# A change to a kernel

A Trainium2 kernel in raw Bass. Each change is traced through the code before it is run; then its result is given, and at the end why.

## The inputs

From the reference program:

~~~python
D_MODEL = 1024
BATCH = 1
SEQ = 256
DEPTH = 2
CHUNK = 64
N_EVEN = (DEPTH + 1) // 2
N_ODD = DEPTH // 2
EPS = 1e-6
ADA_SCALE = 0.5
MIX_WIDTH = D_MODEL
POOL_WIDTH = MIX_WIDTH // 2
POOL_WINDOWS = (2, 4, 8, 16)
N_POOL = len(POOL_WINDOWS)
POOL_GROUP = POOL_WIDTH // N_POOL
S5_WIDTH = MIX_WIDTH - POOL_WIDTH
S5_GROUP = 16
S5_GROUPS = S5_WIDTH // S5_GROUP
S5_STATE = 64
S5_DT_MIN = 1e-3
S5_DT_MAX = 1e-1
M2_INNER = 2 * D_MODEL
M2_HEADDIM = 64
M2_HEADS = M2_INNER // M2_HEADDIM
M2_GROUPS = 8
M2_HPG = M2_HEADS // M2_GROUPS
M2_STATE = 128
M2_CONV = 4
M2_BC = M2_GROUPS * M2_STATE
M2_CONV_DIM = M2_INNER + 2 * M2_BC
M2_PROJ = M2_INNER + M2_CONV_DIM + M2_HEADS
M2_DT_MIN = 1e-3
M2_DT_MAX = 1e-1
FFN_HIDDEN = 2816
N_EXPERTS = 8
TOP_K = 2
EXPERT_HIDDEN = 3584
kernel_name = "hybrid_pool_s5_ssd_moe_streaming_trunk"
~~~

The reference program's inputs, by name, type and shape:

~~~text
x: float32 [1, 256, 1024]
c: float32 [1, 1024]
ada_w: float32 [2, 1024, 6144]
ada_b: float32 [2, 6144]
norm_g: float32 [2, 4, 1024]
mix_w_in: float32 [1, 1024, 1024]
pool_w: float32 [1, 4, 128, 128]
pool_scale: float32 [1, 512]
s5_lam_re: float32 [1, 32, 64]
s5_lam_im: float32 [1, 32, 64]
s5_log_step: float32 [1, 32]
s5_b_re: float32 [1, 32, 64, 16]
s5_b_im: float32 [1, 32, 64, 16]
s5_c_re: float32 [1, 32, 16, 64]
s5_c_im: float32 [1, 32, 16, 64]
s5_d: float32 [1, 512]
s5_w_glu: float32 [1, 512, 512]
mix_w_out: float32 [1, 1024, 1024]
ffn_w_gate: float32 [1, 1024, 2816]
ffn_w_up: float32 [1, 1024, 2816]
ffn_w_down: float32 [1, 2816, 1024]
m2_w_in: float32 [1, 1024, 6176]
m2_conv_w: float32 [1, 4, 4096]
m2_conv_b: float32 [1, 4096]
m2_dt_bias: float32 [1, 32]
m2_a_log: float32 [1, 32]
m2_d: float32 [1, 32]
m2_norm_g: float32 [1, 2048]
m2_w_out: float32 [1, 2048, 1024]
moe_w_router: float32 [1, 1024, 8]
moe_b_router: float32 [1, 8]
moe_w_gate: float32 [1, 8, 1024, 3584]
moe_w_up: float32 [1, 8, 1024, 3584]
moe_w_down: float32 [1, 8, 3584, 1024]
~~~

## The kernel

This version passes the check below. Parts that the changes do not touch are left out, as marked.

~~~python
from contextlib import ExitStack
import concourse.bass as bass
from concourse import mybir
ALU = mybir.AluOpType
ACT = mybir.ActivationFunctionType
AX = mybir.AxisListType
F32 = mybir.dt.float32
I32 = mybir.dt.int32
P = 128
D = 1024
KC = D // P
TOK = 256
NB = TOK // P
EPS = 1e-6
HALF = 512
NADA = 6 * D // HALF
# ... lines 17 to 24 left out
RING = 7
# ... lines 26 to 35 left out
def plan():
    tiles = []
    def put(kind, n, slot):
        tiles.append((kind, n, slot))
    head = [("ada0", n) for n in range(4)] + [("mixin", 1), ("mixin", 0)]
    head += [("ada0", n) for n in range(4, NADA)] + [("glu", 0), ("mixout", 0), ("mixout", 1)]
# ... lines 42 to 57 stand in the diff
    for n, (kind, i) in enumerate(l1):
        put(kind, i, (n - len(l1)) % L1_SLOTS)
    return tiles
TILES = plan()
NTILES = len(TILES)
AT = {(kind, n): i for i, (kind, n, _) in enumerate(TILES)}
ADA = [AT[f"ada{i // NADA}", i % NADA] for i in range(2 * NADA)]
LAST_SLOT6 = max(i for i, t in enumerate(TILES) if t[2] == 6)
MOE0 = NTILES + 1
FILL, LAST_USER = [], []
_fills, _user = [0] * RING, [None] * RING
for _i, (_k, _n, _s) in enumerate(TILES):
    _fills[_s] += 1
    FILL.append(_fills[_s])
    LAST_USER.append(_user[_s])
# ... lines 73 to 78 left out
ORDER.append(("d", 3, 1))
# ... lines 80 to 86 left out
def hybrid_trunk(nc, a, out):
    with ExitStack() as ctx:
# ... lines 89 to 92 left out
        ps = [ctx.enter_context(nc.psum_tensor(f"bank{i}", [P, HALF], F32)) for i in range(8)]
        ring = sb("ring", [P, RING, TILE])
        x = sb("x", [P, NB, D])
        ident = sb("ident", [P, P])
        tri = sb("tri", [P, P])
        after = sb("after", [P, P])
        ones = sb("ones", [P, P])
        slot_iota = sb("slot_iota", [P, P])
        earlier = sb("earlier", [P, NE, NE])
        cols = sb("cols", [P, 3, P])
        mod = sb("mod", [P, 2, 6, KC])
        mod_flat = mod[:, :, :, :].rearrange("p l v k -> p (l v k)")
        modraw = sb("modraw", [P, 2, 4])
        cT = sb("cT", [P, KC, 32])
# ... lines 107 to 121 left out
        def area(at, *shape):
            n = 1
            for s in shape:
                n *= s
            assert at + n <= ARENA, (at, n)
            v = arena[:, at:at + n]
            if len(shape) == 1:
                return v
            names = "abcd"[:len(shape)]
            return v.rearrange(f"p ({' '.join(names)}) -> p {' '.join(names)}",
                               **{k: s for k, s in zip(names, shape)})
        def slot(s, *shape):
            n = 1
            for k in shape:
                n *= k
            names = "abcd"[:len(shape)]
            return ring[:, s, 0:n].rearrange(f"p ({' '.join(names)}) -> p {' '.join(names)}",
                                             **{k: v for k, v in zip(names, shape)})
# ... lines 140 to 146 left out
        lam_re, lam_im = cols[:, 0, 96:112], cols[:, 0, 112:128]
        C_PSCALE, C_S5D, C_M2G, C_CONVB, C_C = 64, 68, 72, 88, 120
        def norm_col(layer, i):
            at = (layer * 4 + i) * KC
            return cols[:, 1, at:at + KC]
        tables = ring[:, 4:6, :].rearrange("p k (q t) -> p k q t", q=NQ)
        bt = slot(6, NQ, 2, P)
        rows = slot(3, 3, P)
# ... lines 155 to 161 left out
        u_tok = area(10240, NB, HALF)
        uT = area(11264, 4, TOK)
        ys = area(12288, 4, TOK)
# ... lines 165 to 171 stand in the diff
        xn = area(14336, NB, D)
        junk_sq = area(16384, 4, HALF)
        sqrt_table = sb("sqrt_table", [P, 4])
# ... lines 175 to 187 left out
        bc = slot(6, 2, NG, TOK)
# ... lines 189 to 191 left out
        dmin = area(13312, 2, HALF)
        mix = area(14336, 2, HALF)
# ... lines 194 to 213 left out
        sg = area(15360, 2, HALF)
        actT = area(16384, 2, 2, 4, P)
        y_sb = area(18432, D)
        hT2 = area(16384, KC, TOK)
        tmp2 = area(4096, NB, D)
        junk_acc = area(6144, NB, D)
        DT, DA, ECS, TOEND, TMP0, TMP1 = range(6)
# ... lines 221 to 227 stand in the diff
            sq_done rg_ready root_in root_done xroot_done out_mm x_ready dve_step             f_mm f_silu f_act
            dt_mm dt_pre dt_exp dt_ln a_exp da_ready cs_mm cs_exp ncs_ready
            xbc_mm conv_done silu_done xs_turned xs_ready b_turned1 btok_ready z_mm z_silu
# ... lines 231 to 234 left out
            last_scaled last_root final stored tile_used""".split()
        s = {n: sem(n) for n in names}
        ring_full = [sem(f"ring_full{i}") for i in range(RING)]
# ... lines 238 to 241 left out
            def inc(self, ins, name):
                ins.then_inc(s[name], 1)
                self.n[name] = self.n.get(name, 0) + 1
            def then(self, ins, name):
                self.inc(ins, name)
                self.eng.wait_ge(s[name], self.n[name])
# ... lines 248 to 272 left out
        def first_counts(eng, name):
            eng.wait_ge(s["cnt_ready"], 1)
            for primed in PRIMED[name]:
                eng.sem_inc(s[primed], 1)
# ... lines 277 to 292 left out
        def _(sp):
            def part(w, n, total):
                return w_cols(w, n * HALF, min(HALF, total - n * HALF)), KC, min(HALF, total - n * HALF)
            def down(n):
# ... lines 297 to 322 left out
            for i, (kind, n, sl) in enumerate(TILES):
                src, k, w = sources[kind](n)
                if LAST_USER[i] is not None:
                    sp.wait_ge(s["tile_used"], LAST_USER[i] + 1)
# ... lines 327 to 333 left out
                sp.dma_start(slot(sl, k, w), src).then_inc(ring_full[sl], 16)
# ... lines 335 to 350 left out
            def load_expert(e, k):
                for what, t, m in ORDER:
                    for h in range(m):
                        j = FIRST[what, t] + h
                        sp.wait_ge(s["tile_used"], k * ITEM + (MOE0 + j - RING + 1))
# ... lines 356 to 364 left out
                        sp.dma_start(dst, src.rearrange("e p k n -> p (e k) n")).then_inc(ring_full[j % RING], 16)
# ... lines 366 to 382 left out
        def _(pool):
# ... lines 384 to 402 left out
            for i, win in enumerate(POOL_WINDOWS):
# ... lines 404 to 409 left out
                pool.wait_ge(s["inv_ready"], 1)
                pool.wait_ge(s["inv_tail"], 4)
                c.then(g.tensor_tensor(b, b, inv_cnt[:, i:i + 1].broadcast_to([P, NB, TOK]), ALU.mult), "band_ready")
            for b in range(NB):
                v = band[:, :, b, b * P:(b + 1) * P]
                c.then(g.tensor_tensor(v, v, ident[:, :].unsqueeze(1).broadcast_to([P, 4, P]), ALU.subtract), "band_ready")
            pool.wait_ge(s["tab_sin"], 2)
            for q in range(NQ):
# ... lines 418 to 426 left out
                c.inc(g.tensor_tensor(qq[:, q % 2, 0, 0], qq[:, q % 2, 0, 0], qq[:, q % 2, 1, 1], ALU.add), "re_ready")
# ... lines 428 to 455 left out
        def _(act):
# ... lines 457 to 463 left out
                load(b_raw[:, i], a[n][0].rearrange("(q g) n h -> (g n) q h", g=2), "s5_in")
            def ada(i):
# ... lines 466 to 472 stand in the diff
                        act.wait_ge(s["x_ready"], 2 * n - 1 + b)
                    c.then(f((xn if n else xn0)[:, b], x[:, b], ACT.Square, accum_out=stat[:, b:b + 1]), "sq_done")
# ... lines 475 to 484 left out
            def hT_high(n, n_mod, shift, dst=hT):
                act.wait_ge(s["turned"], n)
                act.wait_ge(s["gs_ready"], n)
                act.wait_ge(s["mod_ready"], n_mod)
                for kc in range(KC // 2, KC):
                    c.inc(f(dst[:, kc], bank(kc // 2, 2, TOK)[:, kc % 2], ACT.Identity, bias=shift[:, kc:kc + 1],
                            scale=gs[:, kc:kc + 1]), "hT_high")
            def grow_rows(n, dst, base=4):
                act.wait_ge(s["grow_mm"], n)
                for h in range(2):
                    c.inc(f(dst[:, HALF * h:HALF * h + HALF], ps[base + h][:, :], ACT.Copy), "grow_ready")
# ... lines 496 to 499 left out
            c.inc(f(cT[:, :, 0], cols[:, 1, C_C:C_C + KC], ACT.Silu), "c_ready")
# ... lines 501 to 506 left out
            for i in range(4):
                ada(i)
            hT_high(1, 4, mod[:, 0, 0])
# ... lines 510 to 518 left out
            for i in range(8):
                act.wait_ge(s["b_turned"], i + 1)
                c.inc(f(bt[:, 2 * i:2 * i + 2], bank(6 + i % 2, 2, 2, P), ACT.Copy), "bt_ready")
            act.wait_ge(s["band_ready"], 6)
            for h in range(2):
                act.wait_ge(s["u_mm"], h + 1)
                c.inc(f(uT[:, 2 * h:2 * h + 2], bank(4 + h, 2, TOK), ACT.Copy), "u_ready")
            act.wait_ge(s["c_turned"], 1)
            act.wait_ge(s["ct_zero"], 1)
            for h in range(2):
                for j in range(4):
                    at = 32 * j + 16 * h
                    for i in range(2):
                        src = bank(i, 4, P)[64 * h:64 * h + 64, :, at:at + 16]
                        dst = ct[64 * h:64 * h + 64, j:NQ:4, i, at:at + 16]
                        c.inc(f(dst, src, ACT.Copy), "ct_ready")
            table_sines(1)
            def pool_to_sbuf(i):
                act.wait_ge(s["pool_mm"], i + 1)
                c.inc(f(pool_in[:, i % 2], ps[i % 2][:, 0:TOK], ACT.Copy), "pool_in_ready")
            def pool_scaled(i):
                act.wait_ge(s["pool_out_mm"], i + 1)
                c.inc(f(yT[:, i], ps[i % 2][:, TOK:HALF], ACT.Copy,
                        scale=cols[:, 1, C_PSCALE + i:C_PSCALE + i + 1]), "pool_out")
# ... lines 543 to 545 left out
            for q in range(NQ):
                if q < 2:
                    act.wait_ge(s["u_mm"], 3 + q)
                    act.wait_ge(s["bx_ready"], 8)
                    c.inc(f(u_tok[:, q], ps[q][:, :], ACT.Copy), "u_ready")
# ... lines 551 to 554 left out
                if q in ADA_AT:
                    ada(ADA_AT[q])
# ... lines 557 to 560 left out
                act.wait_ge(s["glu_mm"], m + 1)
                c.inc(f(uT[:, m], ps[m][:, 0:TOK], ACT.Sigmoid), "glu_sig")
            act.wait_ge(s["ada_turned"], NADA)
# ... lines 564 to 572 stand in the diff
                    n = 4 * t + j
                    act.wait_ge(s["f_mm"], 2 * n + 1)
# ... lines 575 to 589 stand in the diff
            c.then(f(hd[:, TMP0], hd[:, TMP0], ACT.Exp), "dt_exp")
            c.inc(f(hd[:, TMP0], hd[:, TMP0], ACT.Ln, bias=1.0), "dt_ln")
            def xs_copy(m):
                act.wait_ge(s["xs_turned"], 2 * m + 2)
                c.inc(f(xs[:, :, 2 * P * m:2 * P * (m + 1)], bank(4 + m % 2, NB, 2 * P), ACT.Copy), "xs_ready")
            for n in range(32):
# ... lines 596 to 600 left out
                else:
                    if n == 16:
                        act.wait_ge(s["tile_used"], LAST_SLOT6 + 1)
# ... lines 604 to 610 left out
                if n in (21, 25):
                    h = (n - 21) // 4
                    act.wait_ge(s["b_turned1"], 4 * h + 4)
                    c.inc(f(btok[:, 4 * h:4 * h + 4], bank(4 + h, 4, P), ACT.Copy), "btok_ready")
            for n in range(NB * NG):
                act.wait_ge(s["dec_min"], n + 1)
                c.inc(f(dmin[:, n % 2], dmin[:, n % 2], ACT.Exp), "dec_exp")
                if n % 2:
# ... lines 619 to 621 left out
                    c.inc(f(zs[:, b, HALF * sl:HALF * sl + HALF], ps[6 + zi % 2][:, :], ACT.Silu), "z_silu")
                if 1 <= n <= NG:
                    act.wait_ge(s["st_mm"], n)
                    c.inc(f(st[:, n - 1], ps[4][:, TOK * ((n - 1) % 2):TOK * ((n - 1) % 2) + TOK], ACT.Copy), "st_ready")
            act.wait_ge(s["y_ready"], NB * NG)
            for m in range(1, 8, 2):
                act.wait_ge(s["y_turned"], m + 1)
                for n in (2 * m, 2 * m + 1):
                    c.inc(f(yT1[:, n], bank(m % 4, 2, TOK)[:, n % 2], ACT.Copy,
                            scale=cols[:, 1, C_M2G + n:C_M2G + n + 1]), "yT1_b")
            for b in range(NB):
                c.then(f(junk_y, zs[:, b], ACT.Square, accum_out=stat[:, 12 + b:13 + b]), "sq_done")
            c.inc(f(stat[:, 14:16], stat[:, 12:14], ACT.Sqrt, bias=eps[:, 0:1], scale=1.0 / INNER), "root_done")
            grow_rows(3, grow1, 0)
# ... lines 636 to 642 stand in the diff
            def item(g, k, nb, m):
                def to_hidden(t):
                    past(act, "e_turned", k * 4 + t + 1)
                    for b, w in enumerate(bank_columns(nb, m, WIDTHS[t])):
                        ins = f(actT[:, t % 2, b, 0:w // P], bank(6 + b, w // P, P), ACT.Copy)
                    ins.then_inc(s["actT_ready"], 1)
                for t in range(4):
                    act.wait_ge(s["tile_used"], k * ITEM + (MOE0 + DONE["g", t]))
# ... lines 651 to 657 left out
                act.wait_ge(s["tile_used"], k * ITEM + (MOE0 + ITEM))
                for dst, src in output_parts(nb, m, 0):
                    ins = f(dst, src, ACT.Copy)
# ... lines 661 to 674 left out
        def _(dve):
            c = Counted(dve)
            v = nc.vector
            tt, ts, stt = v.tensor_tensor, v.tensor_scalar, v.scalar_tensor_tensor
# ... lines 679 to 681 left out
            def mods(i):
                dve.wait_ge(s["ada_turned"], i + 1)
                m = modraw[:, i % 2]
                c.then(v.tensor_reduce(m, bank(7, 4, 4, 32)[:, :, :, 0], AX.X, ALU.add), step)
# ... lines 686 to 691 stand in the diff
                    c.then(v.reciprocal(rst[:, b:b + 1], stat[:, 2 + b:3 + b]), step)
                    c.inc(ts((xn if n > 1 else xn0)[:, b], x[:, b], rst[:, b:b + 1], None, ALU.mult), "xn_ready")
            def scale_cols(n, n_mod, scale, g):
                dve.wait_ge(s["mod_ready"], n_mod)
                if n > 1:
                    dve.wait_ge(s["hT_high"], 4 * (n - 1))
                c.then(stt(gs[:, :], scale, 1.0, g, ALU.add, ALU.mult), "gs_ready")
            def hT_low(n, shift, dst=hT):
                dve.wait_ge(s["turned"], n)
                for kc in range(KC // 2):
                    c.inc(ts(dst[:, kc], bank(kc // 2, 2, TOK)[:, kc % 2], gs[:, kc:kc + 1], shift[:, kc:kc + 1],
                             ALU.mult, ALU.add), "hT_low")
            def gate_cols(n, gate, g):
                dve.wait_ge(s["mod_ready"], c.n["mod_ready"])
                if n > 1:
                    dve.wait_ge(s["grow_mm"], n - 1)
                c.inc(tt(gg[:, :], gate, g, ALU.mult), "gg_ready")
            def residual(n, n_sq, n_root, rows_, base=0, prescaled=False):
                dve.wait_ge(s["grow_ready"], 2 * n)
                for k, i in enumerate(OUT_ORDER[n - 1]):
                    dve.wait_ge(s["sq_done"], n_sq - 3 + k)
                    if k == 3:
                        c.inc(tt(stat[:, 8:10], stat[:, 4:8:2], stat[:, 5:8:2], ALU.add), "root_in")
                    at = slice(HALF * (i % 2), HALF * (i % 2) + HALF)
# ... lines 716 to 722 left out
                for b in range(NB):
                    c.inc(stt(x[:, b], tmp[:, b], rst[:, 2 + b:3 + b], x[:, b], ALU.mult, ALU.add), "x_ready")
                dve.wait_ge(s["x_ready"], 2 * n)
            c.inc(v.memset(cT[:, :, :], 0.0), "cT_zero")
            c.inc(v.memset(eps[:, :], EPS), "cT_zero")
            dve.wait_ge(s["rows_turned"], 1)
            c.then(v.tensor_copy(cols[:, :, :], bank(0, 3, P)), "cols_ready")
            c.then(ts(prm[:, LR], lam_re, -1e-4, None, ALU.min), step)
            dve.wait_ge(s["t_iota"], 1)
            for i, win in enumerate(POOL_WINDOWS):
                c.inc(ts(inv_cnt[:, i, 0:16], t_row[:, 0:16], 1.0, float(win), ALU.add, ALU.min), step)
            dve.wait_ge(s[step], c.n[step])
            c.inc(v.reciprocal(inv_cnt[:, :, 0:16], inv_cnt[:, :, 0:16]), "inv_ready")
# ... lines 736 to 791 left out
            def skip(m):
                dve.wait_ge(s["y_mm"], 4 * m + 4)
                c.inc(stt(ys[:, m], uT[:, m], cols[:, 1, C_S5D + m:C_S5D + m + 1], ps[4 + m % 2][:, 0:TOK],
                          ALU.mult, ALU.add), "yskip")
# ... lines 796 to 801 left out
            for q in range(NQ):
# ... lines 803 to 810 left out
                c.inc(tt(t[:, 0, 0], t[:, 0, 0], t[:, 1, 1], ALU.add), step)
# ... lines 812 to 814 left out
                for k in range(2):
                    c.inc(v.tensor_tensor_scan(zz[:, q % 2, k], prm[:, MAG, q:q + 1].broadcast_to([P, TOK]), t[:, k, 0],
                                               0.0, ALU.mult, ALU.add), "z_ready")
                if q:
                    states(q - 1)
                if q - 1 in ADA_AT:
                    mods(ADA_AT[q - 1])
# ... lines 822 to 826 left out
            gate_cols(1, mod[:, 0, 2], norm_col(0, 1))
            for m in range(4):
                dve.wait_ge(s["glu_sig"], m + 1)
# ... lines 830 to 836 stand in the diff
            for t in range(6):
                for j in range(2 if t == 5 else 4):
                    n = 4 * t + j
                    if j == 0 and t >= 2:
                        dve.wait_ge(s["tile_used"], AT["down", t - 2] + 1)
# ... lines 842 to 857 stand in the diff
            dt_bias = bro[:, 0:HEADS].unsqueeze(1).broadcast_to([P, NB, HEADS])
            c.then(tt(hd[:, DA], bank(6, NB, HEADS), dt_bias, ALU.add), step)
            c.inc(stt(hd[:, TMP0], hd[:, DA], -1.0, hd[:, DA], ALU.mult, ALU.min), "dt_pre")
            c.inc(ts(hd[:, DT], hd[:, DA], 0.0, None, ALU.max), step)
# ... lines 862 to 864 left out
            c.then(tt(hd[:, DT], hd[:, DT], hd[:, TMP0], ALU.add), step)
            c.then(stt(hd[:, DA], hd[:, DT], -1.0, hd[:, TMP1, 0:1].broadcast_to([P, NB, HEADS]), ALU.mult, ALU.mult),
                   "da_ready")
            for n in range(32):
# ... lines 869 to 872 left out
                def tap(k):
                    return cols[:, 2, 32 * k + n:32 * k + n + 1]
                c.then(ts(y, p[:, 0:TOK], tap(3), cols[:, 1, C_CONVB + n:C_CONVB + n + 1], ALU.mult, ALU.add), step)
                for k in (2, 1):
                    c.then(stt(y[:, 3 - k:TOK], p[:, 0:TOK - 3 + k], tap(k), y[:, 3 - k:TOK], ALU.mult, ALU.add), step)
                c.inc(stt(y[:, 3:TOK], p[:, 0:TOK - 3], tap(0), y[:, 3:TOK], ALU.mult, ALU.add), "conv_done")
# ... lines 879 to 892 left out
            def gated(n):
# ... lines 894 to 898 left out
                if blk:
                    c.then(tt(o.rearrange("p (j c) -> p j c", j=4), bk[:, TOK:HALF].rearrange("p (j c) -> p j c", j=4),
                              hd[:, ECS, 1, 4 * grp:4 * grp + 4].unsqueeze(2).broadcast_to([P, 4, 64]), ALU.mult), step)
                    c.then(tt(o, o, xd[:, n % 2], ALU.add), step)
                    c.then(tt(o, o, bk[:, 0:TOK], ALU.add), step)
                else:
                    c.then(tt(o, bk[:, 0:TOK], xd[:, n % 2], ALU.add), step)
# ... lines 906 to 909 left out
            c.then(ts(hd[:, NCS], bank(6, 8, NB, HEADS)[:, 2], -1.0, None, ALU.mult), "ncs_ready")
            for n in range(NB * NG):
# ... lines 912 to 917 left out
                for j in range(4):
                    at = 4 * grp + j
                    ins = ts(dmin[:, n % 2, P * j:P * j + P], ps[n % 2][:, P * j:P * j + P],
                             hd[:, NCS, blk, at:at + 1], 0.0, ALU.add, ALU.min)
# ... lines 922 to 930 left out
            for m in range(0, 8, 2):
                dve.wait_ge(s["y_turned"], m + 1)
                for n in (2 * m, 2 * m + 1):
                    c.inc(ts(yT1[:, n], bank(m % 4, 2, TOK)[:, n % 2], cols[:, 1, C_M2G + n:C_M2G + n + 1], None, ALU.mult),
                          "yT1_a")
            root(3)
# ... lines 937 to 943 stand in the diff
            dve.wait_ge(s["logit_mm"], 1)
            r_bias = bro[:, 3 * HEADS:3 * HEADS + NE].unsqueeze(1).broadcast_to([P, NB, NE])
            c.then(tt(rt[:, LOGIT], bank(4, NB, NE), r_bias, ALU.add), step)
# ... lines 947 to 954 left out
            c.then(tt(gt_, gt_, eq_, ALU.add), step)
            c.then(v.tensor_reduce(rt[:, RANK], gt_, AX.X, ALU.add), step)
            c.then(ts(rt[:, SEL], rt[:, RANK], 2.0, None, ALU.is_lt), "mask_ready")
            dve.wait_ge(s["rt_exp"], 1)
            c.then(tt(rt[:, GATE], rt[:, EXPS], rt[:, SEL], ALU.mult), step)
            c.then(v.tensor_reduce(rst[:, 8:10], rt[:, GATE], AX.X, ALU.add), step)
# ... lines 961 to 963 left out
            c.then(stt(rt[:, POS], bank(1, NB, NE), 999.0, rt[:, SEL], ALU.add, ALU.mult), step)
            dve.wait_ge(s["slots_zero"], 1)
            for p in range(2):
                by_expert = slots_of[:, p].rearrange("p e b i -> p i b e")
                c.inc(ts(by_expert[:, 0], rt[:, POS], -1000.0 - P * p, None, ALU.add), step)
# ... lines 969 to 971 left out
            c.inc(ts(cnt_f[:, 0:NE], total, 1.0, None, ALU.max), step)
            c.then(ts(cnt_f[:, NE:2 * NE], total, -float(P), None, ALU.add), step)
# ... lines 974 to 976 left out
            def build_hot(n):
# ... lines 978 to 980 left out
                for b in range(NB):
                    pos, gate, rms = (slots[:, b, i:i + 1] for i in range(3))
                    ts(hot[:, b], slot_iota[:, :], pos, rms, ALU.is_equal, ALU.mult)
                    ins = ts(hotg[:, b], slot_iota[:, :], pos, gate, ALU.is_equal, ALU.mult)
                ins.then_inc(s["hot_ready"], 1)
            def take_tokens(n, used):
                dve.wait_ge(s["tile_used"], used)
                for kc in range(KC):
                    if kc % 4 == 0:
# ... lines 990 to 997 left out
            def products(k, nb, m, t):
                dve.wait_ge(s["tile_used"], k * ITEM + (MOE0 + DONE["u", t]))
# ... lines 1000 to 1003 left out
            def take_outputs(k, nb, m):
                dve.wait_ge(s["tile_used"], k * ITEM + (MOE0 + ITEM))
# ... lines 1006 to 1008 left out
            def add_outputs(k):
                past(dve, "acc_done", k * 4)
                for i in range(4):
                    o = acc[:, i // 2, HALF * (i % 2):HALF * (i % 2) + HALF]
                    past(dve, "scat_mm", k * 4 + i + 1)
                    tt(o, o, ps[SCATTER[i]][:, :], ALU.add).then_inc(s["acc_done"], 1)
# ... lines 1015 to 1052 left out
            for b in range(NB):
                c.inc(stt(x[:, b], tmp2[:, b], rst[:, 2 + b:3 + b], x[:, b], ALU.mult, ALU.add), "final")
        @block.tensor
        def _(pe):
            mm, turn = nc.tensor.matmul, nc.tensor.transpose
            def arrived(i):
                pe.wait_ge(ring_full[TILES[i][2]], 16 * FILL[i])
                return TILES[i][2]
            def chain(out_, pairs, **kw):
                for i, (l, r) in enumerate(pairs):
                    ins = mm(out_, l, r, start=i == 0, stop=i == len(pairs) - 1, **kw)
                return ins
            def stay_warm(n, bk):
                for _ in range(n):
                    mm(ps[bk][:, 0:P], ident[:, :], ident[:, :], start=True, stop=True)
            def first_chain(out_, pairs, n):
                for i, kc in enumerate((0, 4, 1, 5, 2, 6, 3, 7)):
                    pe.wait_ge(s["hT_high" if kc >= 4 else "hT_low"], 4 * (n - 1) + kc % 4 + 1)
                    l, r = pairs[kc]
                    ins = mm(out_, l, r, start=i == 0, stop=i == KC - 1)
                return ins
            def ada_mm(i):
                if i:
                    pe.wait_ge(s["ada_copied"], i)
                w = slot(arrived(ADA[i]), KC, HALF)
                for half in range(2):
                    for j in range(4):
                        kc = 2 * j + half
                        ins = mm(ps[6][32 * j:32 * j + 32, :], cT[:, kc, :], w[:, kc, :], start=half == 0, stop=half == 1)
                ins.then_inc(s["tile_used"], 1)
            def ada_turn(i):
                pe.wait_ge(s["ada_copied"], i + 1)
# ... lines 1085 to 1091 stand in the diff
                    pe.wait_ge(s["xn_ready"], 2 * (n - 1) + b + 1)
                    for kc in range(KC):
                        ins = turn(ps[kc // 2][:, TOK * (kc % 2) + P * b:TOK * (kc % 2) + P * b + P],
                                   (xn if n > 1 else xn0)[:, b, P * kc:P * kc + P], ident[:, :])
                ins.then_inc(s["turned"], 1)
            def row_products(col, base):
                for kc in range(KC):
                    ins = mm(ps[base + kc // 4][:, P * (kc % 4):P * (kc % 4) + P], col[:, kc:kc + 1].broadcast_to([P, P]),
                             ident[:, :], start=True, stop=True)
# ... lines 1101 to 1104 left out
            for i in range(3):
                ins = turn(ps[0][:, P * i:P * i + P], rows[:, i, :], ident[:, :])
# ... lines 1107 to 1109 left out
            for i in range(3):
                ada_mm(i)
                ada_turn(i)
                stay_warm(WARM_ADA, 5)
            ada_mm(3)
            pe.wait_ge(s["cols_ready"], 1)
            turn_x(1)
            ada_turn(3)
            w = slot(arrived(AT["mixin", 1]), KC, HALF)
            for m in range(4):
                pairs = [(w[:, kc, P * m:P * m + P], hT[:, kc]) for kc in range(KC)]
                dst = ps[4 + m // 2][:, TOK * (m % 2):TOK * (m % 2) + TOK]
                ins = chain(dst, pairs) if m else first_chain(dst, pairs, 1)
                if m % 2:
                    ins.then_inc(s["u_mm"], 1)
                    if m == 1:
                        pe.wait_ge(s["mod_ready"], 4)
                        pe.wait_ge(s["bx_ready"], 8)
                    for i in range(2 * m - 2, 2 * m + 2):
                        if i >= 2:
                            pe.wait_ge(s["bt_ready"], i - 1)
                        for k in range(4):
                            ins = turn(ps[6 + i % 2][:, P * k:P * k + P], bx[:, k % 2, 2 * i + k // 2], ident[:, :])
                        ins.then_inc(s["b_turned"], 1)
            pe.wait_ge(s["u_mm"], 2)
            pe.sem_inc(s["tile_used"], 1)
# ... lines 1136 to 1141 left out
            def mixin_pool(b):
# ... lines 1143 to 1145 left out
                chain(ps[b][:, :], [(hT[:, kc, P * b:P * b + P], w[:, kc]) for kc in range(KC)]).then_inc(s["u_mm"], 1)
                if b:
                    pe.wait_ge(s["u_mm"], 4)
                    pe.sem_inc(s["tile_used"], 1)
            def pool_windows(i):
                if i == 0:
                    pe.wait_ge(s["u_ready"], 4)
                    pe.wait_ge(s["band_ready"], 6)
# ... lines 1154 to 1158 left out
            def pool_products(i):
                pe.wait_ge(s["pool_in_ready"], i + 1)
                chain(ps[i % 2][:, TOK:HALF], [(pw[:, i], pool_in[:, i % 2])]).then_inc(s["pool_out_mm"], 1)
# ... lines 1162 to 1173 left out
            def s5_in(q):
                if q >= 2:
                    pe.wait_ge(s["bu_used"], 2 * (q - 1))
                for k in range(2):
                    ins = mm(ps[2 + q % 2][:, TOK * k:TOK * k + TOK], bt[:, q, k], uT[:, q // 4], start=True, stop=True)
                ins.then_inc(s["bu_mm"], 1)
            s5_in(0)
            for q in range(NQ):
                if q + 1 < NQ:
                    s5_in(q + 1)
                if q - 1 in ADA_AT:
                    ada_turn(ADA_AT[q - 1])
# ... lines 1186 to 1193 left out
                if q in ADA_AT:
                    ada_mm(ADA_AT[q])
# ... lines 1196 to 1200 left out
            w = slot(arrived(AT["glu", 0]), 4, HALF)
# ... lines 1202 to 1209 left out
            for h in range(2):
                i = AT["mixout", h]
                w = slot(arrived(i), KC, HALF)
                if h == 0:
                    pe.sem_inc(s["tile_used"], 1)
                for b in range(NB):
                    chain(ps[2 * b + h][:, :], [(yT[:, kc, P * b:P * b + P], w[:, kc]) for kc in range(KC)])\
# ... lines 1217 to 1225 stand in the diff
            def ffn_down(t):
                n = 2 if t == 5 else 4
                w = slot(arrived(AT["down", t]), n, D)
                pe.wait_ge(s["f_act"], 4 * t + n)
                for i in range(4):
                    b, h = i // 2, i % 2
                    for j in range(n):
                        ins = mm(ps[i][:, :], act_f[:, t % 2, j, P * b:P * b + P], w[:, j, HALF * h:HALF * h + HALF],
# ... lines 1234 to 1236 left out
                if t < 5:
                    ins.then_inc(s["tile_used"], 1)
                else:
                    pe.wait_ge(s["out_mm"], 8)
                    pe.sem_inc(s["tile_used"], 1)
            for t in range(6):
                n_f = 2 if t == 5 else 4
                g, u = AT["gate", t], AT["up", t]
                wg = slot(arrived(g), KC, P * n_f)
                wu = slot(arrived(u), KC, P * n_f)
                for j in range(n_f):
                    n = 4 * t + j
                    for k, w in enumerate((wg, wu)):
                        if n:
                            pe.wait_ge(s["f_act" if k else "f_silu"], n)
# ... lines 1252 to 1278 stand in the diff
                    m = n // 2
                    if n % 2 == 0 and m >= 2:
                        pe.wait_ge(s["xs_ready"], m - 1)
                    for b in range(NB):
                        at = TOK * b + P * (n % 2)
                        ins = turn(ps[4 + m % 2][:, at:at + P], xsT[:, n % 2, P * b:P * b + P], ident[:, :])
                    ins.then_inc(s["xs_turned"], 1)
                else:
# ... lines 1287 to 1289 left out
                    turn(ps[4 + g // 4][:, P * (g % 4):P * (g % 4) + P], bc[:, 0, g, 0:P], ident[:, :])\
                        .then_inc(s["b_turned1"], 1)
            pe.wait_ge(s["grow_ready"], 4)
            for n in range(32):
                i = AT["xbc", n // 4]
                if n % 4 == 0:
                    w = slot(arrived(i), KC, HALF)
                if n >= 4:
                    pe.wait_ge(s["conv_done"], n - 3)
                pairs = [(w[:, kc, P * (n % 4):P * (n % 4) + P], hT[:, kc]) for kc in range(KC)]
                if n == 0:
                    pe.wait_ge(s["hT_low"], 10)
                ins = chain(ps[n % 4][:, 0:TOK], pairs) if n else first_chain(ps[0][:, 0:TOK], pairs, 3)
# ... lines 1303 to 1309 stand in the diff
                    ins.then_inc(s["dt_mm"], 1)
                if n % 4 == 3:
                    pe.wait_ge(s["xbc_mm"], n + 1)
                    pe.sem_inc(s["tile_used"], 1)
                if 2 <= n < 26:
                    turn_conv(n - 2)
                if n == 4:
                    pe.wait_ge(s["consts"], 10)
                    pe.wait_ge(s["da_ready"], 1)
                    for k, m in enumerate((tri, after)):
                        for b in range(NB):
# ... lines 1321 to 1327 stand in the diff
                if n % 2 == 0:
                    if zi >= 2:
                        pe.wait_ge(s["z_silu"], zi - 1)
                    if zi < 4:
                        arrived(AT["z", sl])
                w = slot(TILES[AT["z", sl]][2], KC, HALF)
                for kc in range(4 * (n % 2), 4 * (n % 2) + 4):
                    ins = mm(ps[6 + zi % 2][:, :], hT[:, kc, P * b:P * b + P], w[:, kc], start=kc == 0, stop=kc == KC - 1)
                if n % 2:
                    ins.then_inc(s["z_mm"], 1)
                    if b == 1:
                        pe.wait_ge(s["z_mm"], zi + 1)
                        pe.sem_inc(s["tile_used"], 1)
            def y_products(n):
# ... lines 1342 to 1347 left out
                for j in range(4):
                    ins = mm(bk[:, 64 * j:64 * j + 64], mix[:, n % 2, P * j:P * j + P], xdt[:, n % 2, 64 * j:64 * j + 64],
                             start=True, stop=True)
                if blk:
                    pe.wait_ge(s["st_ready"], grp + 1)
                    ins = mm(bk[:, TOK:HALF], bc[:, 1, grp, P:TOK], st[:, grp], start=True, stop=True)
                ins.then_inc(s["y1_mm"], 1)
                if blk == 0:
# ... lines 1356 to 1358 left out
                    mm(ps[4][:, TOK * (n % 2):TOK * (n % 2) + TOK], btok[:, grp], xw[:, n % 2], start=True, stop=True)\
# ... lines 1360 to 1364 left out
            for n in range(NB * NG):
# ... lines 1366 to 1370 left out
                for j in range(4):
                    ins = mm(dec[:, j], da[:, j:j + 1].broadcast_to([P, P]), tri[:, :], start=True, stop=True)
# ... lines 1373 to 1398 left out
            for t in range(4):
# ... lines 1400 to 1415 left out
                if t < 3:
                    ins.then_inc(s["tile_used"], 1)
                else:
                    pe.wait_ge(s["out_mm"], 12)
                    pe.sem_inc(s["tile_used"], 2)
# ... lines 1421 to 1427 left out
            pe.wait_ge(s["hT_high"], 16)
# ... lines 1429 to 1437 left out
            chain(ps[1][:, 2 * NE:3 * NE], [(ones[:, :], sel[:, 0]), (ones[:, :], sel[:, 1])]).then_inc(s["pos_mm"], 1)
# ... lines 1439 to 1452 left out
            def scatter(k, gates):
                past(pe, "y_low", k + 1)
                past(pe, "y_high", k + 1)
                for i in range(4):
                    mm(ps[SCATTER[i]][:, :], gates[:, P * (i // 2):P * (i // 2) + P],
                       y_sb[:, HALF * (i % 2):HALF * (i % 2) + HALF], start=True, stop=True).then_inc(s["scat_mm"], 1)
            def expert(g, k, nb, m, after_gate, after_turns):
                fill = [k * 48 + 16 * FILLS0[i] for i in range(RING)]
                parts, per = P // m, 64 // m
                def expert_tile(what, t, h):
                    j = FIRST[what, t] + h
                    pe.wait_ge(ring_full[j % RING], fill[j % RING] + 16 * (j // RING + 1))
                    return j % RING
                def hidden(what, t, base):
# ... lines 1467 to 1469 left out
                    for half in range(n_tiles):
# ... lines 1471 to 1477 left out
                        ins.then_inc(s["tile_used"], 1)
# ... lines 1479 to 1487 left out
                def output(t):
# ... lines 1489 to 1495 left out
                    for row in range(parts * n):
# ... lines 1497 to 1506 left out
                        if row % 4 == 3:
                            ins.then_inc(s["tile_used"], 1)
# ... lines 1509 to 1562 left out
~~~

## The check

Each version is built for the chip and then run in the instruction-level simulator with its race detector on. The run must end, and the outputs must be finite and agree with the reference within bounds. A version can fail by a data race, a semaphore race, a deadlock, NaN or inf, wrong values, a read of memory that it has not written, or a refusal by the build. The simulator fills memory that was never written with NaN and refuses most reads of bytes that still belong to an earlier tile. The race detector takes semaphore waits and drains, with what follows from them, as order. Queue order serves between TensorE's matmuls and transposes, except in the row-tile case below; on another engine it does not order a compute instruction's write after an earlier compute instruction's read, whatever the distance. It also counts as data races, when nothing orders them, two engines on one PSUM bank and 32-partition quadrant, reads included; two matmuls from different row tiles of one tiling mode into one bank and quadrant; and two Pool instructions in which different Q7 cores both read or both write the same 16 partitions, the cores being counted from each operand's start partition. A wait on an engine's compute instruction covers its earlier compute instructions. Most reads of SBUF or PSUM bytes last written under another tensor's name are refused, padding included.

## Change 1, to the kernel above

~~~diff
--- before.py
+++ after.py
@@ -42,16 +42,13 @@
     for n, (kind, i) in enumerate(head):
         put(kind, i, n % S5_SLOTS)
     ada = [("ada1", n) for n in range(NADA)]
-    ffn = ada[:2]
+    ffn = []
     for t in range(6):
-        ffn += [("gate", t), ("up", t)]
-        if t < 4:
-            ffn.append(ada[2 * t + 2])
+        ffn += [("gate", t), ("up", t), ada[2 * t]]
         if t:
             ffn.append(("down", t - 1))
-        if t < 4:
-            ffn.append(ada[2 * t + 3])
-    ffn += [("down", 5)] + ada[10:]
+        ffn.append(ada[2 * t + 1])
+    ffn.append(("down", 5))
     for n, (kind, i) in enumerate(ffn):
         put(kind, i, (n + 4) % RING)
     l1 = [("xbc", n) for n in range(8)] + [("z", n) for n in range(4)] + [("m2out", n) for n in range(4)]
@@ -165,7 +162,8 @@
         b_raw, bb = area(10240, 2, NQ, 16), area(10752, 2, NQ, 16)
         c_raw = area(12288, 2, 4, P)
         grow = area(13312, D)
-        modparts = area(13312, HALF), area(18944, HALF)
+        modpart = area(13312, HALF)
+        modsum = area(8192, 2, HALF)
         temps = area(14336, 2, 2, 2, TOK)
         zz = area(16384, 2, 2, TOK)
         qq = area(17408, 2, 2, 2, TOK)
@@ -221,7 +219,7 @@
         NCS = TMP0
         LOGIT, EXPS, SEL, GATE, POS, RANK = range(6)
         names = """small_in x_in step_in s5_in c_in pw_in l1_in consts t_iota rows_turned cols_ready cT_zero c_ready
-            ada_copied ada_turned mod_ready inv_ready band_ready
+            ada_copied ada_turned ada_summed ada_columns mod_ready inv_ready band_ready
             step_exp step_ready mag_ready inv_tail turn_ready turn_sin tab_ready tab_sin bx_zero bx_ready b_turned bt_ready c_turned ct_zero ct_ready
             xn_ready turned hT_low hT_high gs_ready u_mm u_ready pool_mm pool_in_ready pool_out_mm pool_out
             bu_mm bu_used z_ready q_ready re_ready im_ready y_mm yskip ys_ready glu_mm glu_sig yT_ready gg_ready grow_mm grow_ready
@@ -466,7 +464,7 @@
                 act.wait_ge(s["tile_used"], ADA[i] + 1)
                 if i:
                     act.wait_ge(s["ada_turned"], i)
-                c.inc(f(modparts[i // NADA], ps[6][:, :], ACT.Copy), "ada_copied")
+                c.inc(f(modpart, ps[6][:, :], ACT.Copy), "ada_copied")
             def squares(n):
                 for b in range(NB):
                     if n:
@@ -564,9 +562,7 @@
             grow_rows(1, grow)
             act.wait_ge(s["q_ready"], 2 * NQ)
             y_squares(1)
-            ada(NADA)
             squares(1)
-            ada(NADA + 1)
             hT_high(2, NADA, mod[:, 0, 3])
             for t in range(6):
                 for j in range(2 if t == 5 else 4):
@@ -575,15 +571,10 @@
                     if n >= 2:
                         act.wait_ge(s["f_act"], n - 1)
                     c.inc(f(silu_f[:, n % 2], ps[4][:, 0:TOK], ACT.Silu), "f_silu")
-                if t < 4:
-                    ada(NADA + 2 * t + 2)
-                    ada(NADA + 2 * t + 3)
             grow_rows(2, grow)
             y_squares(2)
-            ada(2 * NADA - 2)
             squares(2)
-            ada(2 * NADA - 1)
-            hT_high(3, NADA + 10, mod[:, 1, 0])
+            hT_high(3, NADA + 1, mod[:, 1, 0])
             act.wait_ge(s["l1_in"], 96)
             c.inc(f(hd[:, TMP1, 0], bro[:, HEADS:2 * HEADS], ACT.Exp), "a_exp")
             act.wait_ge(s["dt_pre"], 1)
@@ -636,7 +627,7 @@
             act.wait_ge(s["rg_ready"], 1)
             y_squares(3, 4, rst[:, 4:6])
             squares(3)
-            hT_high(4, 2 * NADA, mod[:, 1, 3], hT2)
+            hT_high(4, NADA + 1, mod[:, 1, 3], hT2)
             act.wait_ge(s["rt_pre"], 1)
             c.inc(f(rt[:, EXPS], rt[:, EXPS], ACT.Exp), "rt_exp")
             grow_rows(4, grow2, 6)
@@ -686,6 +677,20 @@
                 layer, n = i // NADA, i % NADA
                 at = layer * 48 + 4 * n
                 c.inc(tt(mod_flat[:, at:at + 4], m, cols[:, 0, at:at + 4], ALU.add), "mod_ready")
+            def sum_rows(n, first):
+                o = modsum[:, n % 2]
+                i = AT["ada1", n]
+                w = slot(TILES[i][2], KC, HALF)
+                if first == 0:
+                    dve.wait_ge(ring_full[TILES[i][2]], 16 * FILL[i])
+                    if n >= 2:
+                        dve.wait_ge(s["ada_columns"], n - 1)
+                for kc in range(first, first + 4):
+                    if kc == 0:
+                        c.then(ts(o, w[:, 0], cT[:, 0, 0:1], None, ALU.mult), step)
+                    else:
+                        c.then(stt(o, w[:, kc], cT[:, kc, 0:1], o, ALU.mult, ALU.add),
+                               "ada_summed" if kc == KC - 1 else step)
             def norm_x(n):
                 for b in range(NB):
                     dve.wait_ge(s["xroot_done"], 2 * (n - 1) + b + 1)
@@ -830,7 +835,6 @@
                 c.inc(tt(yT[:, 4 + m], ys[:, m], uT[:, m], ALU.mult), "yT_ready")
             residual(1, 6, 1, grow)
             norm_x(2)
-            mods(NADA)
             scale_cols(2, NADA, mod[:, 0, 4], norm_col(0, 2))
             hT_low(2, mod[:, 0, 3])
             gate_cols(2, mod[:, 0, 5], norm_col(0, 3))
@@ -842,16 +846,18 @@
                     dve.wait_ge(s["f_mm"], 2 * n + 2)
                     dve.wait_ge(s["f_silu"], n + 1)
                     c.inc(tt(act_f[:, t % 2, j], silu_f[:, n % 2], ps[5][:, 0:TOK], ALU.mult), "f_act")
-                if t < 5:
-                    mods(NADA + 2 * t + 1)
-                if t < 4:
-                    mods(NADA + 2 * t + 2)
+                    if t < 5:
+                        sum_rows(2 * t + j // 2, 4 * (j % 2))
+                    else:
+                        sum_rows(10, 4 * j)
+            sum_rows(11, 0)
+            sum_rows(11, 4)
+            dve.wait_ge(s["ada_columns"], NADA)
+            c.inc(tt(mod_flat[:, 48:96], ps[7][:, 0:48], cols[:, 0, 48:96], ALU.add), "mod_ready")
             residual(2, 12, 2, grow)
             norm_x(3)
-            mods(2 * NADA - 2)
-            scale_cols(3, NADA + 10, mod[:, 1, 1], norm_col(1, 0))
+            scale_cols(3, NADA + 1, mod[:, 1, 1], norm_col(1, 0))
             hT_low(3, mod[:, 1, 0])
-            mods(2 * NADA - 1)
             gate_cols(3, mod[:, 1, 2], norm_col(1, 1))
             dve.wait_ge(s["l1_in"], 96)
             dve.wait_ge(s["dt_mm"], 1)
@@ -937,7 +943,7 @@
             c.inc(v.reciprocal(rst[:, 4:6], stat[:, 14:16]), "rg_ready")
             dve.wait_ge(s["rg_ready"], 1)
             residual(3, 20, 4, grow1, 4, True)
-            scale_cols(4, 2 * NADA, mod[:, 1, 4], norm_col(1, 2))
+            scale_cols(4, NADA + 1, mod[:, 1, 4], norm_col(1, 2))
             norm_x(4)
             gate_cols(4, mod[:, 1, 5], norm_col(1, 3))
             hT_low(4, mod[:, 1, 3], hT2)
@@ -1085,7 +1091,7 @@
                 if i:
                     pe.wait_ge(s["mod_ready"], i)
                 for k in range(4):
-                    ins = turn(ps[7][:, P * k:P * k + P], modparts[i // NADA][:, P * k:P * k + P], ident[:, :])
+                    ins = turn(ps[7][:, P * k:P * k + P], modpart[:, P * k:P * k + P], ident[:, :])
                 ins.then_inc(s["ada_turned"], 1)
             def turn_x(n):
                 for b in range(NB):
@@ -1217,9 +1223,13 @@
                         .then_inc(s["out_mm"], 1)
                 pe.wait_ge(s["out_mm"], 2 * h + 2)
                 pe.sem_inc(s["tile_used"], 1)
-            ada_mm(NADA)
-            ada_turn(NADA)
-            ada_mm(NADA + 1)
+            def ada_columns(n):
+                pe.wait_ge(s["ada_summed"], n + 1)
+                for k in range(4):
+                    ins = mm(ps[7][:, 4 * n + k:4 * n + k + 1], modsum[:, n % 2, P * k:P * k + P], ones[:, 0:1],
+                             start=True, stop=True)
+                ins.then_inc(s["ada_columns"], 1)
+                pe.sem_inc(s["tile_used"], 1)
             pe.wait_ge(s["x_ready"], 2)
             turn_x(2)
             pe.wait_ge(s["grow_ready"], 2)
@@ -1252,27 +1262,18 @@
                         pairs = [(w[:, kc, P * j:P * j + P], hT[:, kc]) for kc in range(KC)]
                         ins = chain(ps[4 + k][:, 0:TOK], pairs) if n or k else first_chain(ps[4][:, 0:TOK], pairs, 2)
                         ins.then_inc(s["f_mm"], 1)
-                if t < 5:
-                    ada_turn(NADA + 2 * t + 1)
                 pe.wait_ge(s["f_mm"], 8 * t + 2 * n_f)
                 pe.sem_inc(s["tile_used"], 2)
-                if t < 4:
-                    ada_mm(NADA + 2 * t + 2)
+                ada_columns(2 * t)
                 if t:
                     ffn_down(t - 1)
-                if t < 4:
-                    ada_turn(NADA + 2 * t + 2)
-                    ada_mm(NADA + 2 * t + 3)
+                ada_columns(2 * t + 1)
             pe.wait_ge(s["gg_ready"], 2)
             pe.wait_ge(s["f_act"], 22)
             row_products(gg, 4).then_inc(s["grow_mm"], 1)
             ffn_down(5)
-            ada_mm(2 * NADA - 2)
-            ada_turn(2 * NADA - 2)
-            ada_mm(2 * NADA - 1)
             pe.wait_ge(s["x_ready"], 4)
             turn_x(3)
-            ada_turn(2 * NADA - 1)
             def turn_conv(n):
                 pe.wait_ge(s["silu_done"], n + 1)
                 if n < 16:
@@ -1303,7 +1304,7 @@
                 ins.then_inc(s["xbc_mm"], 1)
                 if n == 0:
                     pe.wait_ge(s["l1_in"], 96)
-                    pe.wait_ge(s["ada_copied"], 2 * NADA)
+                    pe.wait_ge(s["ada_copied"], NADA)
                     for b in range(NB):
                         ins = chain(ps[6][:, HEADS * b:HEADS * b + HEADS],
                                     [(hT[:, kc, P * b:P * b + P], dtw[:, kc, :]) for kc in range(KC)])
@@ -1321,7 +1322,7 @@
                             at = P + 2 * HEADS * k + HEADS * b
                             ins = mm(ps[6][:, at:at + HEADS], m[:, :], hd[:, DA, b], start=True, stop=True)
                     ins.then_inc(s["cs_mm"], 1)
-            pe.wait_ge(s["mod_ready"], 2 * NADA)
+            pe.wait_ge(s["mod_ready"], NADA + 1)
             def z_part(n):
                 zi = n // 2
                 b, sl = zi // 4, zi % 4
~~~

### Trace

1. Hunks, in order.
   - plan(): the FFN order becomes gate t, up t, ada 2t, down t-1 (t≥1), ada 2t+1, with down 5 last; slots are (n+4)%7.
   - Areas: one `modpart` at 13312; new `modsum` at 8192, 2×512 columns.
   - Names: `ada_summed` and `ada_columns` are added.
   - ACT: `ada()` writes `modpart`; the layer 1 `ada` calls go; `hT_high` counts become NADA+1.
   - DVE: new `sum_rows`; layer 1 `mods` calls go; one add over `ps[7][:, 0:48]`; `scale_cols` counts become NADA+1.
   - PE: `ada_turn` reads `modpart`; layer 1 `ada_mm`/`ada_turn` go; new `ada_columns` writes ps[7] and increments `tile_used`; the `ada_copied` and `mod_ready` waits become NADA and NADA+1.

2. Tile list. t=0 gives 4 tiles, t=1..5 give 5 each, plus down 5: 30, the same as before (12 ada + 12 gate/up + 6 down). First slots: gate0 4, up0 5, ada0 6, ada1 0, gate1 1, up1 2, ada2 3, down0 4 (n=7), ada3 5. All hold at most 8×512 elements a partition, as before. FILL, LAST_USER, ADA and LAST_SLOT6 are recomputed from TILES. LAST_SLOT6 becomes n=23, ada9. Lines 327 to 333, which add load waits, are left out.

3. Does the PE count tiles in list order? Per t: `pe.sem_inc(s["tile_used"], 2)` for gate and up, one in `ada_columns(2 * t)`, one in `ffn_down(t - 1)`, one in `ada_columns(2 * t + 1)`. Program order matches the list, and down 5 comes last. Whether completion order matches is taken up in step 8.

4. Can it deadlock? DVE at t, j=2 waits for ada 2t+1 in the ring. For t≥1 its slot's former user lies 7 tiles back: for t=1, ada3 (n=8) follows up0 (n=1); for t=2, ada5 (n=13) follows ada2 (n=6), released in PE period 1; for t=5, ada11 (n=28) follows ada8 (n=21). Every such release precedes period t on the PE. The loads before it in SP order follow tiles of earlier periods as well. `f_act` for j is issued before `sum_rows`, so the PE's next gate/up step is not held by it. `sum_rows(n, 0)` waits `ada_columns` ≥ n-1: for n=2, the count from `ada_columns(0)`, issued in period 0; for n=11, count 10, from `ada_columns(9)` in period 4. `ada_columns(11)` needs `sum_rows(11, 4)`, which DVE issues after the t=5 loop without waiting on anything later. No cycle appears in the printed lines.

5. Values. `modsum[p, col]` is the sum over kc of w[p, kc, col]·cT[p, kc, 0]. The matmul with `ones[:, 0:1]` contracts p and leaves column P*k+m of the part in partition m at ps[7] column 4n+k. The final add puts it into `mod_flat[:, 48:96]` with the bias, matching the old `at = layer * 48 + 4 * n`. n runs 0..11, so all 48 columns are written. Each `start=True` clears bits of the bank, not data, as the Trainium skill's PSUM page states, and nothing accumulates across these matmuls, so columns of finished parts keep their values.

6. ps[7] and `modsum` ordering. `ada_columns(0)` writes ps[7] after `ada_summed` ≥ 1, which follows DVE's last layer 0 `mods` in DVE order with its waited steps, so that bank read is done. The DVE read waits `ada_columns` ≥ 12. The PE's later `mod_ready` wait is 13, and 12 + 1 increments exist. `modsum` half n%2 is rewritten only after `ada_columns` ≥ n-1, meaning part n-2 was read. In-place `stt` steps each wait by `c.then`; kc=3 also waits before the next half. Which other area covers 8192..9215 is partly in left out lines, so nothing is claimed there. `modpart` equals the old first half; `grow` shares 13312, and ACT waits `ada_turned` ≥ NADA before `grow_rows(1, grow)`.

7. Removed waits. With layer 1 `ada` gone, `ada_copied` ends at 12, matching `pe.wait_ge(s["ada_copied"], NADA)`. DVE reads the ada tile under its own `ring_full` wait with FILL, and the PE's release comes after `ada_summed`, so the release of an ada tile does cover its DVE reader.

8. Does that release also cover the tile before it? In `ada_columns`:
   `pe.wait_ge(s["ada_summed"], n + 1)`, four matmuls, `ins.then_inc(s["ada_columns"], 1)`, `pe.sem_inc(s["tile_used"], 1)`.
   The `sem_inc` is not attached to a matmul. The Trainium skill's PSUM page says a sequencer-only instruction, semaphore ops included, waits only for dispatch of earlier engine instructions, not completion. Other printed releases are mostly guarded by an own-completion wait: `pe.wait_ge(s["f_mm"], 8 * t + 2 * n_f)`, `pe.wait_ge(s["xbc_mm"], n + 1)`, `pe.wait_ge(s["z_mm"], zi + 1)`.
   For `ada_columns(2 * t)` the preceding release is the two-tile `sem_inc`, already after an `f_mm` wait: ordered.
   For `ada_columns(2 * t + 1)`, t≥1, the preceding one is `ffn_down(t - 1)`'s `ins.then_inc(s["tile_used"], 1)`, fired on matmul completion. Only `ada_summed` ≥ 2t+2 stands between. DVE reaches that after `f_act` for n=4t+3 and two `sum_rows`; neither depends on `ffn_down(t - 1)`.

9. With numbers, t=1. Let B be the count before the FFN tiles. After gate1, up1 and ada2 the count is B+7. `ffn_down(0)` should make it B+8 and `ada_columns(3)` B+9. If `ada_summed` ≥ 4 holds already, the sequencer's `sem_inc` can make B+8 while `ffn_down(0)`'s matmuls are still in flight. Waits on B+8: SP's, before loading gate3 (n=14, slot 4, last user n=7), and DVE's `dve.wait_ge(s["tile_used"], AT["down", t - 2] + 1)` at t=2, before rewriting `act_f[:, 0]`. Both are meant to mean that down0 was read, yet either increment can satisfy them.

10. Is it closed elsewhere? The next PE own-completion wait is `f_mm` in period t+1, after this `sem_inc`. For DVE at t=2, `f_mm` 2n+2 with n=8 follows `ffn_down(0)` on the PE and does cover the `act_f` write, but the semaphore wait stays ambiguous; for SP nothing else orders the load. The pattern recurs for t=1..5; at t=5 `ffn_down(5)`'s own `out_mm` wait comes too late for `ffn_down(4)`.

11. Weighing. Order, values and counts hold. The unguarded `sem_inc` after an attached increment on the same semaphore is a structural fault on every schedule, first at t=1, where a wait on `tile_used` can be met by different increments. The overwritten ring slot would be its data-race consequence, possible only on some timings. The forecast is a semaphore race on `tile_used`. The remaining uncertainty is how the detector orders a PE queue increment after earlier matmuls.

Verdict before the run: it fails with a semaphore race (chance of passing: 17 in 100).

### Result

The version failed with a semaphore race.

~~~text
SemaphoreRace: SP (I-135) waits for semaphore $231 tile_used >= 25, which can be met by PE (I-5906) (incremented it to 25) and also by PE (I-5912) (incremented it to 26): on hardware the wait may pass after either.
~~~

## Trying a fix

Steps 8 and 9 found this fault. The base count is 17, so `tile_used` 25 is `ffn_down(0)`'s attached increment and 26 is the bare `sem_inc` of `ada_columns(3)`; SP's wait precedes the load of gate 3. The release needs a wait on its own matmuls' completion.

~~~diff
--- before.py
+++ after.py
@@ -1230,4 +1230,5 @@
                              start=True, stop=True)
                 ins.then_inc(s["ada_columns"], 1)
+                pe.wait_ge(s["ada_columns"], n + 1)
                 pe.sem_inc(s["tile_used"], 1)
             pe.wait_ge(s["x_ready"], 2)
~~~

The wait for `ada_columns` at n + 1 covers the PE's earlier matmuls, those of `ffn_down(t - 1)` included, so each bare `sem_inc` follows the attached one. One helper serves all twelve parts. The counts stay the same, and the awaited matmuls are already issued, so no cycle arises. What remains is a hidden fault, chiefly whether `modsum` at 8192 to 9215 overlaps a live area on left out lines. Chance of passing: 83 in 100.

The patched version passed the check.

The pass confirms the forecast that the wait orders the two increments, and no second fault showed; the patched version was not run on a chip. It cures the fault. "The release needs a wait on its own matmuls' completion" is too strong: completion of `ffn_down(t - 1)` before the `sem_inc` would do. Even parts already follow an `f_mm` wait, so there the release needs no further wait. The `modsum` overlap was a guess at left-out lines.

## Why change 1 failed

The deciding rule is on the Trainium skill's PSUM page: a semaphore op on the sequencer waits for earlier engine instructions to be dispatched, not completed. Before the change, `ada_mm` put its release on a matmul by `ins.then_inc(s["tile_used"], 1)`, and matmuls complete in program order.

By that page a chip could be harmed too: the early count lets gate 3 overwrite slot 4 during `ffn_down(0)`, on some timings and unless a wait on the lines left out holds the load (not run).

The trace in hindsight. The forecast was right, and steps 8 and 9 decided it. Step 4 is false for the last trip: "DVE at t, j=2 waits for ada 2t+1" cannot hold at t=5, where j is 0 or 1 and `sum_rows(11, 0)` runs after the loop; its no-cycle result stands. Step 8 makes the same slip: there is no `f_act` for n=4t+3 at t=5, where the last n is 21; on the printed lines its point, that `ada_summed` does not depend on `ffn_down(t - 1)`, stands. Step 2's "LAST_SLOT6 becomes n=23" rests on the unprinted `L1_SLOTS`, and step 10's "for SP nothing else orders the load" on load lines left out. The result settles the doubt in step 11 about how the detector treats a queue increment after earlier matmuls. The possible overwrite of the slot remains not run; the wait in the patched version rules out that early release.

To carry over. When a change adds a standalone semaphore increment on TensorE's queue, find the previous increment of that semaphore: if it rides on a matmul, check that a wait covering that matmul's completion or an explicit drain stands between the two, or that the new increment is ordered after every wait that the earlier one is meant to meet.
